# A change to a kernel

A Trainium2 kernel in raw Bass. Each change is traced through the code before it is run; then its result is given, and at the end why.

## The inputs

From the reference program:

~~~python
D_MODEL = 1024
BATCH = 1
SEQ = 256
DEPTH = 2
N_A_LAYERS = DEPTH // 2
N_B_LAYERS = DEPTH - N_A_LAYERS
RMS_EPS = 1e-6
GATED_NORM_EPS = 1e-5
SSM_EXPAND = 2
SSM_D_INNER = SSM_EXPAND * D_MODEL
SSM_HEAD_DIM = 64
SSM_N_HEADS = SSM_D_INNER // SSM_HEAD_DIM
SSM_N_GROUPS = 8
SSM_D_STATE = 128
SSM_CONV = 4
SSM_CHUNK = 128
SSM_CONV_DIM = SSM_D_INNER + 2 * SSM_N_GROUPS * SSM_D_STATE
SSM_IN_DIM = SSM_D_INNER + SSM_CONV_DIM + SSM_N_HEADS
ATT_PATTERNS = ((128, 1), (512, 4), (2048, 16))
ATT_N_GROUPS = len(ATT_PATTERNS)
ATT_HEAD_DIM = 128
ATT_HEADS_PER_GROUP = 8
ATT_KV_HEADS_PER_GROUP = 2
ATT_Q_DIM = ATT_N_GROUPS * ATT_HEADS_PER_GROUP * ATT_HEAD_DIM
ATT_KV_DIM = ATT_N_GROUPS * ATT_KV_HEADS_PER_GROUP * ATT_HEAD_DIM
ATT_OUT_DIM = ATT_HEADS_PER_GROUP * ATT_HEAD_DIM
ROPE_DIM = ATT_HEAD_DIM // 4
ROPE_THETA = 500000.0
FFN_DIM = 2816
FFN_CONV = 3
CHUNK = 64
RET_HEADS = 4
RET_QK_DIM = 256
RET_V_DIM = 512
RET_QK_W = RET_HEADS * RET_QK_DIM
def setup_inputs(seed=0):
    out = dict(first_inputs(seed))
    for name, value in second_inputs(seed + 1).items():
        if name != "x":
            out[name + "_2"] = value
    return out
def setup_inputs(seed=0):
    import zlib
    import numpy as np
    out = dict(_drawn_inputs(seed))
    spreads = {}
    factors = {'ssm_conv_b': 2.733,
     'ssm_d': 5.885,
     'ssm_norm': 3.941,
     'kv_norm': 8.0,
     'b_norm': 8.0,
     'ffn_norm': 3.376,
     'b_gate_2': 8.0,
     'ret_gn_g_2': 6.129,
     'conv_ln_g_2': 5.001,
     'conv_ln_b_2': 5.593,
     'b_conv_out_2': 3.33,
     'norm_xattn_g_2': 8.0,
     'norm_mem_g_2': 8.0,
     'norm_ffn_g_2': 2.776,
     'ffn_dw_b_2': 4.089,
     'norm_final_g_2': 2.842}
    for name, (base, spread) in spreads.items():
        noise = np.random.default_rng([zlib.crc32(name.encode()), seed]).standard_normal(out[name].shape)
        drawn = base * np.exp(spread * noise) if base else spread * noise
        out[name] = __import__('jax').numpy.asarray(drawn.astype(out[name].dtype))
    for name, factor in factors.items():
        out[name] = (out[name] * factor).astype(out[name].dtype)
    return out
~~~

## The kernel

This version passes the check below. Parts that the changes do not touch are left out, as marked.

~~~python
from contextlib import ExitStack, contextmanager
import numpy as np
import concourse.bass as bass
import concourse.mybir as mybir
F32 = mybir.dt.float32
F32R = mybir.dt.float32r
I32 = mybir.dt.int32
ACT = mybir.ActivationFunctionType
ALU = mybir.AluOpType
AX_X = mybir.AxisListType.X
P = 128
T = 256
TT = T // P
D = 1024
DC = D // P
SSM_IN = 2048
SSM_C = SSM_IN // P
HEADS_S, HEAD_S = 32, 64
# ... lines 19 to 26 left out
ROPE = 32
# ... lines 28 to 33 left out
NORM_PIECES = 4
# ... lines 35 to 43 left out
CONV_AT, MIX_AT, MEM_AT, XN_AT, HEADS_AT, RET_AT, MIXER_AT, LATE_AT = 0, DC, 22, 0, DC, 6, 22, 22
# ... lines 45 to 47 left out
def segments():
    s = [("xbc", "feat", DC, 16, 0), ("z", "feat", DC, 8, 0), ("ssm_out", "deep", SSM_C, 8, DC)]
    s += [("up_a", "feat", DC, FC, 0), ("down", "pair", FC // 2, 16, DC)]
    s += [("att_k", "feat", DC, 3, 0), ("att_v", "tok", DC, 3, DC), ("att_q", "feat", DC, 12, 2 * DC)]
    s += [("att_o", "feat", DC, 4, 0)]
    s += [("up_a", "feat", DC, FC, 0), ("down", "pair", FC // 2, 16, DC)]
    for _ in range(LAYERS2):
        s += [("glu", "feat", DC, 8, MIXER_AT), ("ret_q", "feat", DC, 4, MIXER_AT), ("ret_k", "feat", DC, 4, MIXER_AT),
              ("ret_v", "tok_pair", DC // 2, 8, MIXER_AT), ("ret_g", "feat", DC, 8, MIXER_AT),
              ("gates", "feat", DC, 8, MIXER_AT), ("ret_out", "deep", 16, 8, RET_AT), ("mem_k", "feat", DC, 4, MEM_AT), ("conv_out", "feat", DC, 4, CONV_AT),
# ... lines 58 to 61 left out
class Seg:
    def __init__(self, name, kind, nk, units, chunk0, base, at):
        self.name, self.kind, self.nk, self.units, self.chunk0 = name, kind, nk, units, chunk0
        self.base, self.at = base, at
        self.size = NARROW if kind == "pair" else WIDE
def plan():
    segs, base, rows = [], 0, {WIDE: 0, NARROW: 0}
    for name, kind, nk, units, chunk0 in segments():
        s = Seg(name, kind, nk, units, chunk0, base, 0)
# ... lines 71 to 78 left out
        n, first = 0, s.base + s.peel
# ... lines 80 to 100 left out
class Engine:
# ... lines 102 to 110 left out
    def passed(self, sem, n):
        self.seen[sem] = self.seen.get(sem, 0) + n
# ... lines 113 to 119 left out
        before = dict(self.seen)
# ... lines 121 to 128 left out
    def sweep(self, seg, body, steps=None):
        for u in range(seg.peel):
            body(u, u)
        first = seg.peel
# ... lines 133 to 139 left out
def build(nc, dram):
# ... lines 141 to 143 left out
    elsewhere = (base_of("att_o")[0] + 2,)
    col, ncol = column_names()
    with ExitStack() as ctx:
# ... lines 147 to 158 left out
        in_hi, in_lo = in_both[:, :, 0], in_both[:, :, 1]
# ... lines 160 to 170 left out
        ARENA = 14400
# ... lines 172 to 182 left out
        xn = view(ARENA - 2048, DC, T)
# ... lines 184 to 263 left out
        inh_ready = sem("inh_ready")
        in_ready = sem("in_ready")
# ... lines 266 to 342 left out
        def walk():
# ... lines 344 to 349 left out
            take.next = lambda: left[0]
            return take
        n = NORM_PIECES
        pieces = [("norm", n), ("groups", GROUPS_S), ("norm", n), ("hid", FC)]
        pieces += [("norms", 2 * n), ("heads", ATT_H), ("norm", n), ("hid", FC)]
        pieces += LAYERS2 * [("norm", n), ("ret", 8), ("memory", n), ("conv", 2), ("mix", 4), ("xheads", XH),
                             ("norm", n), ("hid", FC)]
        piece, made, count = {}, {}, {"all": 0, "vector": 0, "pool": 0}
        for name, n in pieces:
            maker = "pool" if name in ("groups", "hid", "ret", "mix") else "vector"
            piece.setdefault(name, []).append(count["all"])
# ... lines 361 to 375 left out
        def unit_bank(seg, j):
            return acc[(seg.base + j) % (2 if seg.name == "att_q" else 4)]
        def slots(first, n):
            at = first % IN_CHUNKS
            return slice(at, at + n)
# ... lines 381 to 389 left out
        def stages(*first_stack, second):
            for stage in first_stack:
                stage()
            for l in range(LAYERS2):
                for stage in second(l):
                    stage()
# ... lines 396 to 402 left out
        def _(sp):
# ... lines 404 to 421 left out
            def rows(g):
# ... lines 423 to 430 left out
                for half in range(2):
                    sp.dma_start(e_off[g % 3][half * HEAD_S:(half + 1) * HEAD_S].rearrange("p (c l) -> p c l", c=2),
                                 src[1:2].rearrange("a (c k l) -> a k c l", c=2, k=2)[:, half].broadcast_to([HEAD_S, 2, P])
# ... lines 434 to 455 left out
            for s in segs:
# ... lines 457 to 460 left out
                if s.name == "up_a" and layer == 0 and s.base < 50:
# ... lines 462 to 471 left out
        def _(pe):
# ... lines 473 to 475 left out
            def parts(name, nth, n, each, low, per=1, first=0):
                high, made_low = piece[name][nth] + first, made[name][nth] + first
                return [(range(each * p, each * (p + 1)), high + per * (p + 1), low, made_low + per * (p + 1)) for p in range(n)]
            def units(name, second_half=None, after=None, needs=None, bank=None, within=None, early=None, early_at=0, stats=None, wide_tail=False):
# ... lines 480 to 484 left out
                def body(u, j):
# ... lines 486 to 498 left out
                    elif seg.name in ("up_a", "up_b") and j >= TWO_FROM:
# ... lines 500 to 503 left out
                    if seg.name == "att_q" and j >= 2:
# ... lines 505 to 507 left out
                    def product(m, k, w, moving, start=False, stop=False):
                        first = early_at if early is not None and j < EARLY else seg.chunk0
# ... lines 510 to 516 left out
                    if seg.name in ("up_a", "up_b") and TWO_FROM <= j < TWO_TO:
                        banks = two_banks(seg, j)
                        def both_inputs(m, ks):
                            for k in ks:
                                ins = mm(banks[m][:], hi[:, k, m * P:(m + 1) * P], in_both[:, seg.chunk0 + k].rearrange("p a l -> p (a l)"),
# ... lines 522 to 525 left out
                        for m in range(2):
                            for k in range(nk):
                                mm(banks[m][:, 0:T], lo[:, k, m * P:(m + 1) * P], in_hi[:, seg.chunk0 + k, :], start=False, stop=False)
                        for m in range(2):
                            last = both_inputs(m, range(1, nk))
                    elif side_by_side(seg.name, j, seg.units):
                        begins, ends = not (pair and j % 2), not pair or j % 2 == 1
                        def both_parts(ks):
                            for k in ks:
                                first = seg.chunk0 - (22 if seg.name == "ssm_out" and k >= 14 else 0)
# ... lines 536 to 543 left out
                        for k in range(nk):
                            if pair and j % 2 and k == nk - 3:
                                pe.wait_ge(gin_ready, second_half)
                            last = product(0, k, lo, in_hi)
                        if ends:
                            last = both_parts(range(1 if begins else 0, nk))
                    elif early == -1 and j == 0:
                        for m in range(tiles):
                            for k in range(nk):
# ... lines 553 to 561 left out
                                product(m, k, hi, in_hi, start=k == 0)
                            for k in range(nk):
                                if m == 0:
                                    pe.wait_ge(early_lo, k + 1)
                                product(m, k, hi, in_lo)
                            for k in range(nk):
# ... lines 568 to 571 left out
                                last = product(m, k, lo, in_hi, stop=k == nk - 1)
                    elif early is not None and j < EARLY:
                        for m in range(tiles):
                            for k in range(nk):
                                if j == 0 and m == 0:
                                    pe.wait_ge(early_hi, DC * (early + 1) + k + 1)
                                product(m, k, hi, in_hi, start=k == 0)
                                product(m, k, lo, in_hi)
                            for k in range(nk):
                                if j == 0 and m == 0:
                                    pe.wait_ge(early_lo, DC * (early + 1) + k + 1)
                                last = product(m, k, hi, in_lo, stop=k == nk - 1)
# ... lines 584 to 588 left out
                            if j == EARLY - 1 and m == 0 and early == -1:
                                pe.wait_ge(ssm_in, 16 * 3)
                                pe.wait_ge(val_ready, NORM_PIECES)
                                dt_products(0)
                    elif needs and j == (0 if early is None else EARLY):
                        for m in range(tiles):
                            for chunks, high, _, _ in needs:
                                if m == 0:
                                    pe.wait_ge(inh_ready, high)
                                for k in chunks:
                                    product(m, k, hi, in_hi, start=k == 0)
                                    product(m, k, lo, in_hi)
                            for chunks, _, low_sem, low in needs:
                                if m == 0:
                                    pe.wait_ge(low_sem, low)
                                for k in chunks:
                                    last = product(m, k, hi, in_lo, stop=k == nk - 1)
                    else:
                        for m in range(tiles):
                            for k in range(nk):
                                if pair and j % 2 and k == nk - 3:
                                    pe.wait_ge(gin_ready, second_half)
                                product(m, k, hi, in_hi, start=k == 0 and not (halves and j % 2))
                                product(m, k, hi, in_lo)
                                last = product(m, k, lo, in_hi, stop=k == nk - 1 and not (halves and j % 2 == 0))
# ... lines 614 to 618 left out
                def groups(u, pieces):
# ... lines 620 to 625 left out
                    for ready, signal in ((0, 1), (2, 3)):
                        for piece_of in pieces:
                            pe.wait_ge(inh_ready if ready == 0 else piece_of[2], piece_of[signal])
                            for k in piece_of[0]:
                                c = seg.chunk0 + k - (22 if k >= 14 else 0)
                                out = acc[g % 4][:, 0:T]
                                if ready == 0:
                                    mm(out, hi[:, k, :], in_hi[:, c, :], start=k == 0, stop=False)
                                    mm(out, lo[:, k, :], in_hi[:, c, :], start=False, stop=False)
                                else:
                                    last = mm(out, hi[:, k, :], in_lo[:, c, :], start=False, stop=k == nk - 1)
# ... lines 637 to 639 left out
            def some_chunks(seg, u, ks, back, high, low, low_sem=in_ready):
# ... lines 641 to 646 left out
                pe.wait_ge(inh_ready, high)
                pe.wait_ge(low_sem, low)
                for m in range(2):
                    out, at = acc[g % 4][:, m * T:(m + 1) * T], slice(m * P, (m + 1) * P)
                    for k in ks:
                        c = seg.chunk0 + k
                        mm(out, hi[:, k, at], in_hi[:, c, :], start=k == 0 and m == 0, stop=False)
                        mm(out, hi[:, k, at], in_lo[:, c, :], start=False, stop=False)
                        last = mm(out, lo[:, k, at], in_hi[:, c, :], start=False, stop=k == DC - 1 and m == 1)
# ... lines 656 to 684 left out
            def ssd_second(g):
# ... lines 686 to 690 left out
                for t in range(TT):
                    for h in range(4):
                        c, half = h // 2, h % 2 * HEAD_S
                        last = mm(pC[half:half + HEAD_S, (2 * c + t) * P:(2 * c + t + 1) * P], xdt[:, t, h, :],
# ... lines 695 to 719 left out
            def dt_products(t):
                for k in range(DC):
                    last = mm(pB[:, t * HEADS_S:(t + 1) * HEADS_S], xn[:, k, t * P:(t + 1) * P], w_dt[:, k, :],
# ... lines 723 to 727 left out
            def mamba():
# ... lines 729 to 762 left out
                E.passed(in_ready, NORM_PIECES)
                project("xbc", after=first_half, needs=parts("norm", 0, NORM_PIECES, DC // NORM_PIECES, in_ready),
                        early=-1, early_at=DC)
                E.passed(silu_ready, 16)
                project("z", after=second_half, within=within_second)
                early_groups = parts("groups", 0, 4, 2, gin_ready)
                late_groups = parts("groups", 0, GROUPS_S, 2, gin_ready)[4:7] + [
                    (range(14, 16), piece["groups"][0] + GROUPS_S, group_low, 1)]
# ... lines 771 to 778 left out
                E.passed(gin_ready, GROUPS_S - 1)
                E.passed(y_ready, GROUPS_S)
# ... lines 781 to 784 left out
            def ffn(name, nth, early):
                def run():
                    E.passed(in_ready, NORM_PIECES)
                    project(name, needs=parts("norm", nth, NORM_PIECES, DC // NORM_PIECES, in_ready),
                            early=early, early_at=LATE_AT, stats=norm_stats, wide_tail=early > 0)
                    E.wait(gin_ready, FC // 2)
                    E.passed(gin_ready, FC // 2)
                    project("down", E.seen[gin_ready], after=memory_stats if early == 0 else None)
                return run
# ... lines 794 to 808 left out
            def att_turn(h):
                pe.wait_ge(pn_v, 2 * h + 2)
                if h:
                    pe.wait_ge(pt_a, 3 * h)
                    if h >= 2 or h % 2 == 0:
                        pe.wait_ge(in_ready, made["heads"][0] + (h if h == 7 else h - h % 2))
# ... lines 815 to 820 left out
            def att_out(h, beside):
                pe.wait_ge(pt_a, 3 * h + (4 if beside else 3))
                if h:
                    pe.wait_ge(in_ready, made["heads"][0] + h)
# ... lines 825 to 831 left out
            def attention():
                E.passed(in_ready, NORM_PIECES)
                project("att_k", early=1, stats=norm_stats)
                project("att_v", needs=parts("norms", 0, NORM_PIECES, DC // NORM_PIECES, in_ready))
                E.passed(in_ready, NORM_PIECES)
                def heads(u, j):
                    if j in turns_at:
                        att_turn(turns_at[j])
                    if j in scores_at:
                        att_scores(scores_at[j])
                    if j in outs_at:
                        att_out(outs_at[j], j in turns_at)
                project("att_q", after=heads, needs=parts("norms", 0, NORM_PIECES, DC // NORM_PIECES, in_ready, first=NORM_PIECES))
                seg, unit, _ = units("att_o")
                def some(u, ks):
                    some_chunks(seg, u, ks, 1, piece["heads"][0] + ks[-1] + 1, made["heads"][0] + ks[-1] + 1)
                some(0, (0, 1))
                att_scores(6)
                att_out(5, False)
                some(0, (2, 3))
                att_scores(7)
                some(0, (4,))
                att_turn(6)
                some(0, (5,))
                some(1, (0, 1))
                att_out(6, False)
                some(1, (2,))
                att_turn(7)
                some(1, (3,))
                some(0, (6,))
                att_out(7, False)
                some(1, (4, 5))
                some(0, (7,))
                some(1, (6, 7))
                E.passed(in_ready, ATT_H)
                for u in range(2, seg.units):
                    unit(u, u)
# ... lines 869 to 895 left out
            def mixer(l):
                def run():
                    E.passed(in_ready, NORM_PIECES)
                    project("glu", needs=parts("norm", 3 + 2 * l, NORM_PIECES, DC // NORM_PIECES, in_ready),
# ... lines 900 to 927 left out
                    E.wait(in_ready, NORM_PIECES)
                    project("mem_k")
                    E.wait(in_ready, 2)
                    project("conv_out")
                    E.passed(gin_ready, 4)
                    seg, unit, _ = units("mix")
                    def some(u, ks):
                        n = ks[-1] // 2 + 1
                        some_chunks(seg, u, ks, 3, piece["mix"][l] + n, made["mix"][l] + n, gin_ready)
# ... lines 937 to 961 left out
            def x_out(l, h):
# ... lines 963 to 966 left out
                if h >= 2:
                    pe.wait_ge(in_ready, made["xheads"][l] + h - 1)
# ... lines 969 to 974 left out
            def cross(l):
                def run():
# ... lines 977 to 992 left out
                    def some(u, ks):
                        some_chunks(seg, u, ks, 3, piece["xheads"][l] + ks[-1] // 2 + 1, made["xheads"][l] + ks[-1] // 2 + 1)
# ... lines 995 to 1001 left out
                    E.passed(in_ready, XH)
# ... lines 1003 to 1005 left out
            ffn_b = lambda l: ffn("up_b", 4 + 2 * l, 5 + 3 * l)
            stages(mamba, ffn("up_a", 1, 0), attention, ffn("up_a", 2, 2), second=lambda l: (mixer(l), cross(l), ffn_b(l)))
# ... lines 1008 to 1017 left out
        def _(dve):
# ... lines 1019 to 1022 left out
            def split(u, seg, j):
# ... lines 1024 to 1028 left out
                tt(w_lo[g % RAW][:, 0:n], raw[g % RAW][:, 0:n], w_hi[g % HI][:, 0:n], ALU.subtract).then_inc(lo_ready, 1)
# ... lines 1030 to 1088 left out
            def residual(name, nth=None, gain=None, at=0, twice=False, beside=None, final=False):
# ... lines 1090 to 1097 left out
                def early_parts(c, n):
                    for m in range(n):
                        ts(in_hi[:, bass.ds(c + (at + m), 1), :], x[:, bass.ds(c + m, 1), :], column(c, m), None, ALU.mult
                           ).then_inc(early_hi, 1)
                    for m in range(n):
                        dve.wait_ge(early_hi, c + (DC * (nth + 1) + m + 1))
                        stt(out=in_lo[:, bass.ds(c + (at + m), 1), :], in0=x[:, bass.ds(c + m, 1), :], scalar=column(c, m),
                            in1=in_hi[:, bass.ds(c + (at + m), 1), :], op0=ALU.mult, op1=ALU.subtract).then_inc(early_lo, 1)
# ... lines 1106 to 1176 left out
                E.passed(sum_ready, 1 + DC)
# ... lines 1178 to 1180 left out
            def residual_pairs(name, nth, gain, at):
# ... lines 1182 to 1185 left out
                    dve.wait_ge(unit_done, seg.base + u + 1)
                    bank = acc[(seg.base + u) % 4]
                    for m in range(2):
                        c = x[:, 2 * u + m, :]
                        ins = tt(c, bank[:, m * T:(m + 1) * T], c, ALU.add)
                        E.mark(ins) if m == 0 else ins.then_inc(acc_free, 1)
                def low(u):
                    for c in (2 * u, 2 * u + 1):
                        dve.wait_ge(early_hi, DC * (nth + 1) + c + 1)
                        stt(out=in_lo[:, at + c, :], in0=x[:, c, :], scalar=wcol(gain, c), in1=in_hi[:, at + c, :],
                            op0=ALU.mult, op1=ALU.subtract).then_inc(early_lo, 1)
                def sums_of(u):
                    E.wait(square_a)
                    for m in range(2):
                        dve.wait_ge(sum_ready, 2 * u + (sums + 1 + m))
                        tt(ssum, ssum, sq2[:, m, :], ALU.add).then_inc(sum_ready, 1)
                if seg.base + 2 not in elsewhere:
                    split(2, seg, 2)
                add(0)
                add(1)
                split(3, seg, 3)
                low(0)
                low(1)
                sums_of(0)
                sums_of(1)
                split(4, seg, 4)
                add(2)
                low(2)
                sums_of(2)
                add(3)
                dve.wait_ge(acc_free, seg.base + 4)
                for c in (6, 7):
                    ts(in_hi[:, at + c, :], x[:, c, :], wcol(gain, c), None, ALU.mult).then_inc(early_hi, 1)
                low(3)
                sums_of(3)
                split(5, seg, 5)
                E.passed(sum_ready, 1 + DC)
                dve.wait_ge(acc_free, seg.base + seg.units)
                dve.wait_ge(sum_ready, E.seen[sum_ready])
            def squares(src, c):
                tt(sq[:, c:c + 2, :], src[:, c:c + 2, :], src[:, c:c + 2, :], ALU.mult).then_inc(sq_ready, 1)
            def reciprocal_std(out):
                E.wait(std_ready)
                E.mark(recip(out, std[:]))
                E.settle()
            def scaled(name, src, r, out, signal, chunks=range(DC)):
                for c in chunks:
                    column = two_gain[:, c:c + 1] if name is None else wcol(name, c)
                    ins = stt(out=out[:, c, :], in0=src[:, c, :], scalar=column, in1=r[:], op0=ALU.mult, op1=ALU.mult)
                    if c % (DC // NORM_PIECES) == DC // NORM_PIECES - 1:
                        ins.then_inc(signal, 1)
                    else:
                        E.mark(ins)
            def low_parts(src, chunk0, pieces, each, first=0):
                for n in range(first, pieces):
                    E.wait(inh_ready)
                    cs_ = slots(chunk0 + n * each, each)
# ... lines 1243 to 1257 stand in the diff
                banks = banks_of(u)
                for late in range(1, SSM_TAPS):
                    for m in range(2):
                        w = wcol("ssm_conv_w", chunks[m] * SSM_TAPS + SSM_TAPS - 1 - late)
                        if late > 1:
                            E.settle(1)
                        o = cv[u % 3][:, m, late:T]
                        ins = stt(out=o, in0=banks[m][:, 0:T - late], scalar=w, in1=o, op0=ALU.mult, op1=ALU.add)
                        E.mark(ins) if late < SSM_TAPS - 1 or m == 0 else ins.then_inc(acc_free, 1)
            def dt_first():
                dve.wait_ge(ssm_in, 16 * 3)
                dve.wait_ge(dt_mm, 1)
                tt(dt_raw, pB[:, 0:64].rearrange("p (t h) -> p t h", t=TT), dtb.unsqueeze(1).broadcast_to([P, TT, HEADS_S]),
                   ALU.add).then_inc(dt_v, 1)
            def dt_second():
                flat = lambda v: v.rearrange("p t h -> p (t h)")
                dve.wait_ge(dt_a, 1)
                ts(flat(dt_one), flat(dt_exp), 1.0, None, ALU.add).then_inc(dt_v, 1)
                dve.wait_ge(dt_v, 2)
                E.mark(ts(flat(dt_fix), flat(dt_one), -1.0, None, ALU.add))
                E.settle()
                E.mark(tt(dt_fix, dt_exp, dt_fix, ALU.subtract))
                E.mark(recip(flat(dt), flat(dt_one)))
                E.settle()
                E.mark(tt(dt_fix, dt_fix, dt, ALU.mult))
            def dt_third():
                dve.wait_ge(dt_a, 2)
                E.settle()
                E.mark(stt(out=dt, in0=dt_raw, scalar=0.0, in1=dt_log, op0=ALU.max, op1=ALU.add))
                E.settle()
                E.mark(tt(dt, dt, dt_fix, ALU.add))
                E.settle()
                stt(out=adt, in0=dt, scalar=-1.0, in1=ea.unsqueeze(1).broadcast_to([P, TT, HEADS_S]),
                    op0=ALU.mult, op1=ALU.mult).then_inc(dt_v, 1)
            def ssd_in(g):
                hs = slice(4 * g, 4 * g + 4)
                dve.wait_ge(ssd_tr, g + 1)
                if g:
                    dve.wait_ge(ydiag_mm, g)
                E.mark(tt(xdt, pA[:].rearrange("p (t h d) -> p t h d", t=TT, h=4),
                          dt[:, :, hs].unsqueeze(3).broadcast_to([P, TT, 4, HEAD_S]), ALU.mult))
                E.settle()
                if g == 0:
                    dve.wait_ge(dt_a, 3)
                E.mark(tt(xw, xdt[:, 0], dec_st[:, hs].unsqueeze(2).broadcast_to([P, 4, HEAD_S]), ALU.mult))
            def ssd_product(g):
                dve.wait_ge(dec_a, g + 1)
                dve.wait_ge(copy_a, g + 1)
                cb = pB[:, P:3 * P].rearrange("p (t l) -> p t l", t=TT)
                tt(seg_m[g % 2], seg_m[g % 2], cb.unsqueeze(2).broadcast_to([P, TT, 4, P]), ALU.mult).then_inc(m_v, 1)
            def ssd_inner(g):
                dve.wait_ge(ydiag_mm, g + 1)
                for c in range(2):
                    y = xbc[:, 2 * g + c, :]
                    E.mark(stt(out=y, in0=y, scalar=wcol("ssm_d", 2 * g + c), in1=pC[:, c * T:(c + 1) * T],
                               op0=ALU.mult, op1=ALU.add))
# ... lines 1314 to 1342 left out
            def mamba():
                nc.vector.memset(ones[:], 1.0).then_inc(ones_in, 1)
                dve.wait_ge(cols_in, 16)
                def first_split(half):
                    at = slice(half * WIDE // 2, (half + 1) * WIDE // 2)
                    if half == 0:
# ... lines 1349 to 1351 left out
                    tt(w_lo[0][:, at], raw[0][:, at], w_hi[0][:, at], ALU.subtract).then_inc(lo_ready if half else half_lo, 1)
                for i in range(DC // 2):
                    dve.wait_ge(x_in[i], 16)
                    for c in (2 * i, 2 * i + 1):
                        ts(in_hi[:, DC + c, :], x[:, c, :], wcol("a_norm", c), None, ALU.mult).then_inc(early_hi, 1)
                    for c in (2 * i, 2 * i + 1):
                        dve.wait_ge(early_hi, c + 1)
                        stt(out=in_lo[:, DC + c, :], in0=x[:, c, :], scalar=wcol("a_norm", c), in1=in_hi[:, DC + c, :],
                            op0=ALU.mult, op1=ALU.subtract).then_inc(early_lo, 1)
# ... lines 1361 to 1369 left out
                scaled("a_norm", x, rstd, xn, val_ready)
                scale_unit(xbc_seg, -1, 0)
                low_parts(xn, 0, NORM_PIECES // 2, DC // NORM_PIECES)
                scale_unit(xbc_seg, -1, 1)
                low_parts(xn, 0, NORM_PIECES, DC // NORM_PIECES, first=NORM_PIECES // 2)
# ... lines 1375 to 1413 left out
                E.passed(silu_ready, 16 + GROUPS_S)
# ... lines 1415 to 1443 left out
                dve.wait_ge(inh_ready, piece["groups"][0] + GROUPS_S)
                tt(in_lo[:, 0:2, :], xbc[:, 14:16, :], in_hi[:, 0:2, :], ALU.subtract).then_inc(group_low, 1)
                E.passed(inh_ready, GROUPS_S)
# ... lines 1447 to 1457 left out
            def ffn_a(layer):
                def run():
                    nth = 2 * layer
                    norm(f"ffn_norm{layer}", nth)
                    hid0 = made["hid"][layer]
                    conv, seg = f"ffn_conv{layer}", take("up_a")
# ... lines 1464 to 1509 left out
                    E.passed(silu_ready, FC)
                    E.passed(inh_ready, FC)
# ... lines 1512 to 1519 left out
            def ffn_b(l):
                def run():
                    norm(f"f_norm{l}", 5 + 3 * l)
# ... lines 1523 to 1555 left out
                    for u in range(TWO_FROM, TWO_TO):
# ... lines 1557 to 1559 left out
                        E.passed(silu_ready, 1)
# ... lines 1561 to 1566 left out
                    E.passed(inh_ready, FC)
# ... lines 1568 to 1589 left out
            def att_low(h):
                dve.wait_ge(inh_ready, piece["heads"][0] + h + 1)
                tt(in_lo[:, h, :], turn_z[:, 0:T], in_hi[:, h, :], ALU.subtract).then_inc(in_ready, 1)
# ... lines 1593 to 1600 left out
            def attention():
                norm("kv_norm", 1, DC)
                project("att_k", nth=1)
                dve.wait_ge(tab_in, 16)
                def queries(u, j, banks):
                    if j == 0:
                        dve.wait_ge(in_ready, made["norms"][0] + NORM_PIECES)
                        scaled("b_norm", x, rstd, xn, val_ready)
                    if j == 1:
                        low_parts(xn, 2 * DC, NORM_PIECES, DC // NORM_PIECES)
# ... lines 1611 to 1613 left out
                project("att_v", None, queries)
                seg = take("att_q")
# ... lines 1616 to 1641 left out
                split(2, take.next(), 2)
                att_low(6)
                att_low(7)
                E.passed(inh_ready, ATT_H)
                nc.vector.tensor_copy(small[:, 8:9], tables[:, 640:641]).then_inc(tab_free, 1)
                residual_pairs("att_o", 2, "ffn_norm1", LATE_AT)
# ... lines 1648 to 1671 left out
            def rotary(u, j, banks):
# ... lines 1673 to 1681 left out
                E.mark(tt(qk[:, bass.ds(u, 1), o, :], rt[:, 0:1, :], rt[:, 3:4, :], ALU.subtract))
# ... lines 1683 to 1726 left out
            def mixer(l):
                def run():
                    norm(f"mix_norm{l}" if l else None, 3 + 3 * l, MIXER_AT)
# ... lines 1730 to 1770 left out
                    E.passed(inh_ready, 8)
                    def conv_end(u, j, banks):
# ... lines 1773 to 1787 left out
                        if j == 5:
                            low_parts(mem_t, MEM_AT, NORM_PIECES, DC // NORM_PIECES)
# ... lines 1790 to 1795 left out
                    def normed(u, j, banks):
                        if j in (1, 2):
                            low_parts(cvo[:, 4 * j - 4:], CONV_AT + 4 * j - 4, 1, 4)
# ... lines 1799 to 1811 left out
                    E.passed(inh_ready, 4)
# ... lines 1813 to 1831 left out
            def x_low(l, h):
                dve.wait_ge(inh_ready, piece["xheads"][l] + h + 1)
                at = HEADS_AT + 2 * h
                tt(in_lo[:, at:at + 2, :], (pD, pB)[h % 2][:].rearrange("p (c l) -> p c l", c=2), in_hi[:, at:at + 2, :], ALU.subtract
                   ).then_inc(in_ready, 1)
            def cross(l):
                def run():
# ... lines 1839 to 1861 left out
                    E.passed(inh_ready, XH)
# ... lines 1863 to 1872 left out
            stages(mamba, ffn_a(0), attention, ffn_a(1), second=lambda l: (mixer(l), cross(l), ffn_b(l)))
            finish()
        @block.scalar
        def _(act):
# ... lines 1877 to 1925 left out
            def high_parts(src, chunk0, pieces, each, ready=None):
                for n in range(pieces):
                    if ready is not None:
                        E.wait(ready)
                    copy(in_hi[:, slots(chunk0 + n * each, each), :], src[:, n * each:(n + 1) * each, :]
                         ).then_inc(inh_ready, 1)
            def norm(chunk0=0, roots=norm_root):
                seg = take.next()
# ... lines 1934 to 1936 left out
                high_parts(xn, chunk0, NORM_PIECES, DC // NORM_PIECES, val_ready)
# ... lines 1938 to 1942 left out
            def residual(name, nth, gain, at):
                seg = take(name)
                def high(u):
                    act.wait_ge(acc_free, seg.base + u + 1)
                    for c in (2 * u, 2 * u + 1):
                        fn(in_hi[:, at + c, :], x[:, c, :], ACT.Copy, scale=wcol(gain, c)).then_inc(early_hi, 1)
# ... lines 1949 to 2016 left out
            def group_high(g):
                act.wait_ge(scaled_v, g + 1)
                at = DC + 2 * g if g < 7 else 0
                copy(in_hi[:, at:at + 2, :], xbc[:, 2 * g:2 * g + 2, :]).then_inc(inh_ready, 1)
            def mamba():
# ... lines 2022 to 2035 left out
                high_parts(xn, 0, NORM_PIECES, DC // NORM_PIECES, val_ready)
# ... lines 2037 to 2054 left out
                def tap(u):
# ... lines 2056 to 2058 left out
                    if u == 2:
                        act.wait_ge(in_ready, NORM_PIECES)
# ... lines 2061 to 2142 left out
                E.passed(y_ready, GROUPS_S)
                act.wait_ge(rest_in, 32)
                project("ssm_out")
            def hidden(ready):
                def use(u, j, banks):
# ... lines 2148 to 2151 left out
                    copy(in_hi[:, bass.ds(u + DC, 1), :], f_h[:, r, :].unsqueeze(1)).then_inc(inh_ready, 1)
                return use
            def ffn_a(layer):
                def run():
                    norm()
                    seg, conv = take("up_a"), f"ffn_conv{layer}"
# ... lines 2158 to 2160 left out
                    def high(u):
                        E.wait(hid_ready)
                        copy(in_hi[:, u + DC, :], f_h[:, u % 2, :]).then_inc(inh_ready, 1)
# ... lines 2164 to 2202 left out
            def ffn_b(l):
                def run():
                    norm()
# ... lines 2206 to 2209 left out
                    def high(u):
                        copy(in_hi[:, u + DC, :], f_h[:, u % 2, :]).then_inc(inh_ready, 1)
# ... lines 2212 to 2257 left out
            def att_high(h):
                act.wait_ge(o_mm, h + 1)
                copy(in_hi[:, h, :], turn_z[:, 0:T]).then_inc(inh_ready, 1)
# ... lines 2261 to 2271 left out
            def attention():
                norm(DC)
                project("att_k", lambda u, j, banks: rope_out(u, acc[(segs[5].base + u) % 4], 1.0), nth=1)
                v_copy = copy_out(tokens_of(v_tok))
                def values(u, j, banks):
                    v_copy(u, j, banks)
                    if j == 1:
                        high_parts(xn, 2 * DC, NORM_PIECES, DC // NORM_PIECES, val_ready)
                project("att_v", values, steps={a_order: 1})
                seg = take("att_q")
# ... lines 2282 to 2302 left out
                split(2, take.next(), 2)
# ... lines 2304 to 2318 left out
                residual("att_o", 2, "ffn_norm1", LATE_AT)
# ... lines 2320 to 2366 left out
            def ret_high(l, u):
                act.wait_ge(gated_v, 8 * l + u + 1)
                copy(in_hi[:, 2 * u + RET_AT:2 * u + RET_AT + 2, :], ret_y[:, 2 * u:2 * u + 2, :]).then_inc(inh_ready, 1)
            def mixer(l):
                def run():
                    norm(MIXER_AT, norm_root if l else two_roots)
# ... lines 2373 to 2398 left out
                    def conv_stats(u, j, banks):
# ... lines 2400 to 2402 left out
                        if j == 3:
                            high_parts(mem_t, MEM_AT, NORM_PIECES, DC // NORM_PIECES, val_ready)
# ... lines 2405 to 2412 left out
                    def conv_branch(u, j, banks):
# ... lines 2414 to 2417 left out
                        E.wait(lnn_v, NORM_PIECES // 2)
# ... lines 2419 to 2423 left out
                    def mixed(u, j, banks):
                        E.wait(val_ready)
                        copy(in_hi[:, bass.ds(u * 2 + MIX_AT, 2), :], gate[:, bass.ds(u * 2 + DC, 2), :]).then_inc(inh_ready, 1)
# ... lines 2427 to 2440 left out
                copy(x_pt[:, h], pC[:].rearrange("p (s l) -> p s l", s=TT)).then_inc(xpt_a, 1)
            def x_high(l, h):
                act.wait_ge(xo_mm, XH * l + h + 1)
                at = HEADS_AT + 2 * h
                copy(in_hi[:, at:at + 2, :], (pD, pB)[h % 2][:].rearrange("p (c l) -> p c l", c=2)).then_inc(inh_ready, 1)
            def cross(l):
                def run():
                    q = take("mem_q")
                    split(2, q, 2)
                    norm_root()
                    split(3, q, 3)
                    for u in range(4):
                        if u >= 2:
                            split(u + 2, q, u + 2)
                        if u >= 2:
                            x_exp(l, u - 2)
                        if u == 3:
                            x_turned(l, 0)
                    v = take("mem_v")
                    v_out = wide_out(v.base, x_v)
                    for u in range(4):
                        if u == 3:
                            act.wait_ge(unit_done, v.base + u + 1)
                            v_out(u, u, None)
                        split(u + 2, v, u + 2)
                        if u == 1:
                            act.wait_ge(unit_done, v.base + u + 1)
                            v_out(u, u, None)
                        if u < 2:
                            x_exp(l, u + 2)
                        if u < 3:
                            x_turned(l, u + 1)
                        if u == 2:
                            x_high(l, 0)
                            x_high(l, 1)
                    x_high(l, 2)
                    x_high(l, 3)
                    residual_tiles("mem_o", 5 + 3 * l)
                return run
            stages(mamba, ffn_a(0), attention, ffn_a(1), second=lambda l: (mixer(l), cross(l), ffn_b(l)))
            root_table()
            E.wait(ssum_ready)
            root(pB[:, 0:2], 1.0 / D, "eps_rms", std_ready, small[:, 0:2])
        @block.gpsimd
        def _(pool):
            E = Engine(pool, p_order)
            take = walk()
            tt, ts, stt = nc.gpsimd.tensor_tensor, nc.gpsimd.tensor_scalar, nc.gpsimd.scalar_tensor_tensor
            def skip(*names):
                for n in names:
                    take(n)
            def low_parts(name, first_piece, dst, src, before=None):
                seg = take(name)
                def body(u, j):
                    if before:
                        before(u, j)
                    pool.wait_ge(inh_ready, u + (first_piece + 1))
# ... lines 2498 to 2503 stand in the diff
                    pool.wait_ge(silu_ready, u + (gates + 1))
                    if TWO_FROM <= u < TWO_TO:
                        pool.wait_ge(val_taps, (TWO_TO - TWO_FROM) * n + u - TWO_FROM + 1)
                    else:
                        pool.wait_ge(acc_free, u + (seg_base + 1))
                    pool.wait_ge(gin_ready, u + (made["hid"][n] - 1))
                    tt(f_h[:, j % 2, :], f_s[:, j % 2, :], f_v[:, j % 2, :], ALU.mult).then_inc(hid_ready, 1)
                def multiply_sum(u, j):
                    if not TWO_FROM <= u < TWO_TO:
                        return
                    pool.wait_ge(silu_ready, 16 + GROUPS_S + n * FC + 8 * (n - 1) + u + 1)
                    pool.wait_ge(acc_free, u + (seg.base + 1))
                    pool.wait_ge(gin_ready, u + (made["hid"][n] - 1))
                    tt(f_h[:, j % 2, :], f_s[:, j % 2, :], f_b[:, j % 2, 0, :], ALU.mult).then_inc(hid_ready, 1)
# ... lines 2518 to 2523 stand in the diff
                seg = None
# ... lines 2525 to 2530 stand in the diff
                    low_parts("conv_out", piece["mix"][l], lambda u: bass.ds(u * 2 + MIX_AT, 2),
                              lambda u, j: gate[:, bass.ds(u * 2 + DC, 2), :])
                    skip("mix")
                return run
            def ssd_mask(g):
                pool.wait_ge(rows_in[g % 2], 32 * (g // 2 + 1))
                seg = seg_m[g % 2].rearrange("p t h l -> p (t h) l")
                tt(seg, seg, tri_mask.unsqueeze(1).broadcast_to([P, TT * 4, P]), ALU.add).then_inc(seg_v, 1)
            def mamba():
                for g in range(GROUPS_S):
                    ssd_mask(g)
                for g in range(GROUPS_S - 1):
                    pool.wait_ge(inh_ready, piece["groups"][0] + g + 1)
# ... lines 2544 to 2550 stand in the diff
    k, n = w.shape
    v = w.reshape(k // P, P, n // P, P)
    if order is not None:
        v = v[:, :, order]
    nk, per = (8, 2) if k == D else ((16, 1) if k == 16 * P else (FC // 2, 1))
    if k == FFN:
        v = v.reshape(2, nk, P, n // P, P).transpose(3, 0, 2, 1, 4)
        return v.reshape(-1, P, nk * P)
    v = v.reshape(nk, P, n // P // per, per, P).transpose(2, 1, 0, 3, 4)
    return v.reshape(-1, P, nk * per * P)
def wide_tiles(w):
    k, n = w.shape
    v = w.reshape(2, k // P // 2, P, n // 512, 512).transpose(3, 0, 2, 1, 4)
    return v.reshape(-1, P, k // P // 2 * 512)
def columns(v):
    return np.asarray(v).reshape(-1, P).T
def constants():
    f = np.float32
    i = np.arange(P)
    tri = (i[:, None] <= i[None, :])
    out = {"ident": np.eye(P, dtype=f), "ones": np.ones((P, P), f)}
    pos = np.arange(T).astype(f)
    half = ROPE // 2
    inv = np.power(f(500000.0), -np.arange(0, ROPE, 2, dtype=f) / f(ROPE)).astype(f)
    ang = (pos[None, :] * inv[:, None]).astype(f)
    t1 = np.zeros((P, 2048), f)
    t1[:, 1792:1920] = tri
    t1[:, 1920:2048] = np.where(tri, f(0), f(NEG))
    t1[0:2 * ROPE, 0:T] = 1
    for first, sign in ((0, f(-1)), (ROPE, f(1))):
        t1[first:first + half, 0:T] = np.cos(ang)
        t1[first:first + half, T:2 * T] = sign * np.sin(ang)
    for t, at in ((0, 640), (1, 1024)):
        w = (t + 1) * P
        rel = (t * P + i)[:, None] - np.arange(w)[None, :]
        for g, (win, dil) in enumerate(zip(ATT_WINDOW, ATT_DILATION)):
            seen = (rel >= 0) & (rel <= win) & (rel % dil == 0)
            t1[:, at + g * w:at + (g + 1) * w] = np.where(seen, f(0), f(NEG))
    out["tables1"] = t1
    dec = np.zeros((P, RH, 384), f)
    for h in range(RH):
        lg = np.log(1.0 - 2.0 ** (-5.0 - h))
        m, n = np.arange(T)[:, None], np.arange(T)[None, :]
        full = np.where(m // RCHUNK == n // RCHUNK, np.exp(lg * np.abs(n - m)),
                        np.where(m // RCHUNK < n // RCHUNK, np.exp(lg * np.maximum(n - m, 0)), 0.0)) * RQK ** -0.5
        dec[:, h, 0:T] = full[0:P]
        dec[:, h, T:384] = full[P:, P:]
    out["decay"] = dec.reshape(P, RH * 384)
    return out
def arrays(v):
    f = np.float32
    v = {k: np.asarray(a) for k, a in v.items()}
    pairs = np.arange(2 * FC).reshape(2, FC).T.reshape(-1)
    wi = v["ssm_w_in"][0]
    q_order = np.arange(ATT_G * ATT_H).reshape(ATT_G, ATT_H // 2, 2).transpose(1, 0, 2).reshape(-1)
    wide, narrow = [], []
# ... lines 2607 to 2610 left out
    half = ROPE // 2
    dims = np.concatenate([np.arange(half), np.arange(ROPE, ROPE + half), np.arange(half, ROPE), np.arange(ROPE + half, HD)])
# ... lines 2613 to 2664 left out
~~~

## The check

Each version is built for the chip and then run in the instruction-level simulator with its race detector on. The run must end, and the outputs must be finite and agree with the reference within bounds. A version can fail by a data race, a semaphore race, a deadlock, NaN or inf, wrong values, a read of memory that it has not written, or a refusal by the build. The simulator fills memory that was never written with NaN and refuses most reads of bytes that still belong to an earlier tile.

## Change 1, to the kernel above

~~~diff
--- before.py
+++ after.py
@@ -1243,15 +1243,14 @@
                     tt(in_lo[:, cs_, :], src[:, n * each:(n + 1) * each, :], in_hi[:, cs_, :], ALU.subtract
                        ).then_inc(in_ready, 1)
             def norm(name, nth, chunk0=0):
-                seg, half = take.next(), NORM_PIECES // 2
+                seg = take.next()
                 split(2, seg, 2)
                 reciprocal_std(rstd[:])
                 scaled(name, x, rstd, xn, val_ready)
                 scale_unit(seg, nth, 0)
-                low_parts(xn, chunk0, half, DC // NORM_PIECES)
                 scale_unit(seg, nth, 1)
                 split(3, seg, 3)
-                low_parts(xn, chunk0, NORM_PIECES, DC // NORM_PIECES, first=half)
+                E.passed(inh_ready, NORM_PIECES)
             def conv4(u):
                 chunks = conv_chunks(u)
                 dve.wait_ge(tap_a, u + 1)
@@ -2498,6 +2497,12 @@
                     d = dst(u)
                     tt(in_lo[:, d, :], src(u, j), in_hi[:, d, :], ALU.subtract).then_inc(gin_ready, 1)
                 E.sweep(seg, body)
+            def norm_low_parts(first_piece, chunk0):
+                each = DC // NORM_PIECES
+                for n in range(NORM_PIECES):
+                    pool.wait_ge(inh_ready, first_piece + n + 1)
+                    d = slots(chunk0 + n * each, each)
+                    tt(in_lo[:, d, :], xn[:, n * each:(n + 1) * each, :], in_hi[:, d, :], ALU.subtract).then_inc(in_ready, 1)
             def ffn(name, n):
                 def multiply(u, j):
                     seg_base, gates = seg.base, 16 + GROUPS_S + n * FC
@@ -2518,6 +2523,7 @@
                 def run():
                     nonlocal seg
                     seg = take.next()
+                    norm_low_parts(piece["norm"][n + 1 if name == "up_a" else 2 * n], 0)
                     low_parts(name, piece["hid"][n], lambda u: bass.ds(u + DC, 1), lambda u, j: f_h[:, j % 2].unsqueeze(1),
                               multiply if name == "up_a" else multiply_sum)
                     skip("down")
@@ -2525,6 +2531,7 @@
                 return run
             def mixer(l):
                 def run():
+                    norm_low_parts(piece["norm"][3 + 2 * l], MIXER_AT)
                     skip("glu", "ret_q", "ret_k", "ret_v")
                     low_parts("ret_g", piece["ret"][l], lambda u: bass.ds(u * 2 + RET_AT, 2), lambda u, j: ret_y[:, bass.ds(u * 2, 2), :])
                     skip("gates", "ret_out", "mem_k")
@@ -2544,7 +2551,10 @@
                     d = slice(DC + 2 * g, DC + 2 * g + 2)
                     tt(in_lo[:, d, :], xbc[:, 2 * g:2 * g + 2, :], in_hi[:, d, :], ALU.subtract).then_inc(gin_ready, 1)
                 skip("xbc", "z", "ssm_out")
-            stages(mamba, ffn("up_a", 0), lambda: skip("att_k", "att_v", "att_q", "att_o"),
+            def attention():
+                norm_low_parts(piece["norms"][0], DC)
+                skip("att_k", "att_v", "att_q", "att_o")
+            stages(mamba, ffn("up_a", 0), attention,
                    ffn("up_a", 1), second=lambda l: (mixer(l), lambda: skip("mem_q", "mem_v", "mem_o"),
                                                      ffn("up_b", 2 + l)))
 def tiles(w, order=None):
~~~

### Trace

1. Hunks in order.
 - DVE `norm`: both `low_parts(xn, ...)` calls go, with their four `E.wait(inh_ready)` and four `in_ready` increments. `E.passed(inh_ready, NORM_PIECES)` is added.
 - Pool `norm_low_parts`: new. It waits on `inh_ready`, reads `xn` and `in_hi`, writes `in_lo` and increments `in_ready`.
 - Pool `ffn`: calls it with `piece["norm"][n + 1 if name == "up_a" else 2 * n]` and chunk 0.
 - Pool `mixer`: calls it with `piece["norm"][3 + 2 * l]` and `MIXER_AT`.
 - Pool `attention`: replaces the skip lambda and calls it with `piece["norms"][0]` and `DC`.

2. Are the piece indices right? The list `pieces` names "norm" in this order: mamba (0), first up_a (1), second up_a (2), then per layer mixer and up_b, giving 3, 4, 5, 6. Pool ffn: n=0 gives 1, n=1 gives 2; for `ffn("up_b", 2 + l)`, 2n is 4 then 6. PE uses `ffn("up_b", 4 + 2 * l, ...)`, so 4 and 6. Mixer gives 3 and 5, as PE has. Attention uses the first four of the eight "norms". All agree.

3. Are the slots right? Pool's trips with DC=8 and NORM_PIECES=4 have each=2. For ffn, d = 0:2, 2:4, 4:6, 6:8, and xn chunks match. Attention: 8:10 through 14:16, as ACT `norm(DC)`. Mixer: 22:24 up to 28:30, as ACT `norm(MIXER_AT, ...)`. DC+FC chunks (u+DC with hidden chunks to 29) imply at least 30 slots, and `slots` is the same function the removed code used. Every norm that called DVE `norm` has a Pool call: ffn_a(0), attention, ffn_a(1), then mixer and ffn_b for each l. Mamba calls `low_parts` itself on DVE and has no Pool call. No stage is doubled or lost in what is printed.

4. Does the total of `in_ready` stay the same? Each norm gave four increments from DVE and now gives four from Pool. `made` still counts "norm" under vector, which is the `in_ready` count; `gin_ready` counts are untouched. DVE's tracked `inh_ready` count advanced by four through `E.wait` in `low_parts`; `E.passed` adds four at once. So later relative waits on DVE stay aligned.

5. Can the two producers of `in_ready` overlap, so that a wait is met by the wrong increment?
 - DVE then Pool: in attention `att_low(6)`, `att_low(7)` precede `residual_pairs`, then `norm` with `scaled(...)` on val_ready. ACT waits on val_ready, copies, increments `inh_ready`; Pool waits on `first_piece + n + 1`. DVE's queue is strict FIFO, and PE's att_o units, whose residual DVE consumed, waited on those heads' increments. Ordered. The same chain holds for `x_low` before ffn_b.
 - Pool then DVE: in attention, the DVE increments for b_norm follow `dve.wait_ge(in_ready, made["norms"][0] + NORM_PIECES)`, which needs all four Pool increments. In the mixer, the next DVE increments are for `mem_t` at a later projection; DVE reaches them after glu units, and PE's later glu units waited on `in_ready` through `needs`. In cross, `x_low` comes later still.
 - Pool then Pool: one queue, with PE-dependent stages between.
 No wait is found that a foreign increment can meet.

6. Does Pool read `xn` and `in_hi` after they are written? For piece 0: DVE scales chunks 0,1 and increments `val_ready`; ACT `E.wait(ready)` then copies into `in_hi` and increments `inh_ready`; Pool waits for it. Both operands are covered transitively. Each piece has its own value, n=3 included.

7. Is `in_lo` free when Pool writes it? ACT writes `in_hi` at the same slots before incrementing `inh_ready`, after DVE's norm, which follows a residual that needed all units of the previous projection. PE's reads of the low slots lie in those same units. Pool's write is later than that. Early parts sit at 22 to 29 for ffn (`LATE_AT`), away from 0 to 7.

8. Is `xn` overwritten while Pool still reads it? Before the change DVE did both this reading and the overwriting. In attention, `scaled("b_norm", x, rstd, xn, val_ready)` overwrites all eight chunks at att_v unit 0. The line directly above it waits for `in_ready` at norms+4, and those four increments are now Pool's completions. The GPSIMD page of the Trainium skill says a completed instruction's writes have landed and its reads are drained, so this closes it. It also covers ACT's high copies, which Pool waited for. In ffn and mixer the next `scaled` into `xn` comes at least a stage later, behind PE units gated by `in_ready`.

9. `xn = view(ARENA - 2048, DC, T)` lies in an arena. Could another buffer over those 2048 words be written during the early units, before `in_ready` gates PE? Such writers would be DVE's taps, ACT's silu or a DMA. The other views and SP's gates are left out, so this cannot be settled. In attention `xn` must survive att_k anyway, as the region is needed again right after it; for ffn and glu no printed line places a buffer there.

10. Is `in_hi` overwritten under Pool? ffn hidden copies go to u+8, so 8 to 29, off 0 to 7. Attention's second high copy goes to 16 to 23 against 8 to 15. Mixer norm uses 22 to 29; ret goes to 6 to 21, and memory reuses 22 after many PE units. Clear.

11. Deadlock? Pool's in-order queue in ffn now does the norm parts before `multiply`. These need only ACT `norm()`, which precedes any silu of the stage. PE's early units run without `in_ready`; unit EARLY waits for it, and Pool has nothing in front that needs that unit. For attention, Pool's previous work is the last hid multiplies, which `down` already consumed. DVE's wait before b_norm therefore ends. In the mixer the norm parts precede the ret_g sweep. No cycle appears.

12. Legality: `nc.gpsimd.tensor_tensor` subtract, SBUF operands only, same tensors `in_lo` and `in_hi` that Pool's group code already names, shape [128, 2, 256]. GpSimd touches no PSUM here. Each core reads partitions it owns, and `norm_low_parts` rereads no Pool result. `slots`, `xn` and `piece` are in the enclosing scope, and the local `attention` shadows nothing on Pool.

13. Did DVE lean on the removed waits for ACT? After `norm`, DVE's next overwrite of something ACT's high parts read is `xn`, closed in step 8. `scale_unit` and `split` use their own waits, in unprinted or unchanged lines.

14. Weighing: indices, counts, slots and ordering agree. The riskiest new access is Pool's read of `xn` against b_norm's rewrite, closed by `dve.wait_ge(in_ready, made["norms"][0] + NORM_PIECES)`. What remains is an unseen arena alias of `xn` during early units, which would be a data race. The forecast is a pass.

Verdict before the run: it passes the check (chance of passing: 77 in 100).

### Result

The version passed the check. It also gave the right result on a Trainium2 chip.

## Why change 1 passed

A near version deadlocked:

~~~text
DeadlockException: Deadlock detected!
simulate(): machine quiescent with 58 timeline(s) still parked — deadlock:
  core 0 I-17916: parked on SemWait { wait: SyncWait { sync_type: semaphore, id: 134, ant_name: Some("in_ready"), wait_mode: sem_ge_imm, wait_value: Some(12), wait_reg: None }, receive_overhead_ns: 7 }
  core 0 I-22540: parked on SemWait { wait: SyncWait { sync_type: semaphore, id: 107, ant_name: Some("unit_done"), wait_mode: sem_ge_imm, wait_value: Some(74), wait_reg: None }, receive_overhead_ns: 8 }
[cut]
~~~

From that version to this one:

~~~diff
--- before.py
+++ after.py
@@ -2498,8 +2498,8 @@
                     tt(in_lo[:, d, :], src(u, j), in_hi[:, d, :], ALU.subtract).then_inc(gin_ready, 1)
                 E.sweep(seg, body)
-            def norm_low_parts(nth, chunk0):
+            def norm_low_parts(first_piece, chunk0):
                 each = DC // NORM_PIECES
                 for n in range(NORM_PIECES):
-                    pool.wait_ge(inh_ready, piece["norm"][nth] + n + 1)
+                    pool.wait_ge(inh_ready, first_piece + n + 1)
                     d = slots(chunk0 + n * each, each)
                     tt(in_lo[:, d, :], xn[:, n * each:(n + 1) * each, :], in_hi[:, d, :], ALU.subtract).then_inc(in_ready, 1)
@@ -2524,5 +2524,5 @@
                     nonlocal seg
                     seg = take.next()
-                    norm_low_parts(n + 1 if name == "up_a" else 2 * n, 0)
+                    norm_low_parts(piece["norm"][n + 1 if name == "up_a" else 2 * n], 0)
                     low_parts(name, piece["hid"][n], lambda u: bass.ds(u + DC, 1), lambda u, j: f_h[:, j % 2].unsqueeze(1),
                               multiply if name == "up_a" else multiply_sum)
@@ -2532,5 +2532,5 @@
             def mixer(l):
                 def run():
-                    norm_low_parts(3 + 2 * l, MIXER_AT)
+                    norm_low_parts(piece["norm"][3 + 2 * l], MIXER_AT)
                     skip("glu", "ret_q", "ret_k", "ret_v")
                     low_parts("ret_g", piece["ret"][l], lambda u: bass.ds(u * 2 + RET_AT, 2), lambda u, j: ret_y[:, bass.ds(u * 2, 2), :])
@@ -2552,5 +2552,8 @@
                     tt(in_lo[:, d, :], xbc[:, 2 * g:2 * g + 2, :], in_hi[:, d, :], ALU.subtract).then_inc(gin_ready, 1)
                 skip("xbc", "z", "ssm_out")
-            stages(mamba, ffn("up_a", 0), lambda: skip("att_k", "att_v", "att_q", "att_o"),
+            def attention():
+                norm_low_parts(piece["norms"][0], DC)
+                skip("att_k", "att_v", "att_q", "att_o")
+            stages(mamba, ffn("up_a", 0), attention,
                    ffn("up_a", 1), second=lambda l: (mixer(l), lambda: skip("mem_q", "mem_v", "mem_o"),
                                                      ffn("up_b", 2 + l)))
~~~

The change empties the DVE `norm` of its low parts for every caller, attention's `norm("kv_norm", 1, DC)` included. The easiest thing to break is therefore a stage where Pool does not take over. The new Pool `attention` with `norm_low_parts(piece["norms"][0], DC)` keeps it right.

The near version still had the lambda that only skips att_k, att_v, att_q and att_o. From the code, `made["norms"][0]` is 8: four increments from mamba and four from the first ffn. Nothing there took `in_ready` beyond 8. `dve.wait_ge(in_ready, made["norms"][0] + NORM_PIECES)` asks for 12, the value in the message. I-17916 is likely that DVE wait, since PE's `needs` for att_v would ask for 9 first. The wait on `unit_done` is likely downstream.

In this version that same wait has a second job. `scaled("b_norm", x, rstd, xn, val_ready)` rewrites `xn`, which Pool still reads. The four increments it waits for are attached to Pool's subtractions, and the Trainium skill's GPSIMD page makes completion mean that reads have drained and writes have landed. The rule that decides is from the code: each removed increment needs exactly one replacement in every stage.

The trace in hindsight. The forecast was right. Steps 3 and 4 decided it: one Pool call for each DVE `norm`, and four increments for four. Step 8 closed the rewrite of `xn`. Step 11 is false in "Pool's previous work is the last hid multiplies, which `down` already consumed": each sweep trip ends with the `in_lo` subtraction that increments `gin_ready`, and PE's waits for down are on `gin_ready`; the conclusion stands. Step 9 rested on left-out views and left an arena alias open; the pass with the race detector finds no such race in the simulated run, and the right result on the chip shows no harm in the runs made. Step 7 is false in "PE's reads of the low slots lie in those same units" for the first ffn: `ssm_out` reads slots 8 to 21 and 0 to 1, and the earlier reads of slots 2 to 7 are in `z` and before; and for the `up_b` ffns: `mem_o` reads slots 8 to 15, and the earlier reads of slots 0 to 7 are in `mem_q`; PE runs those first, so the conclusion stands. Step 9 also gives a wrong reason for "`xn` must survive att_k anyway": `scaled("b_norm", x, rstd, xn, val_ready)` reads `x` and only rewrites `xn`; the old contents are needed only until Pool has read them. Step 13 relied on unprinted lines for `scale_unit`.

To carry over. When a shared helper stops signalling and another engine takes the work over, list every caller of the helper and check that each stage has one replacement with the same number of increments. Then check that the next overwrite of the source waits for the new reader's completion.
